# A change to a kernel

A Trainium2 kernel in raw Bass. Each change is traced through the code before it is run; then its result is given, and at the end why.

## The inputs

From the reference program:

~~~python
D_MODEL = 2048
BATCH = 1
SEQ = 256
DEPTH = 2
HEAD_DIM = 128
N_HEADS = D_MODEL // HEAD_DIM
MIX_WIDTH = N_HEADS * HEAD_DIM
N_SB_HEADS = N_HEADS // 2
N_FOX_HEADS = N_HEADS - N_SB_HEADS
SB_WIDTH = N_SB_HEADS * HEAD_DIM
FOX_WIDTH = N_FOX_HEADS * HEAD_DIM
P_IN = 3 * SB_WIDTH + 4 * FOX_WIDTH + N_FOX_HEADS
D_FF = (11 * D_MODEL) // 4
N_EXPERTS = 8
TOP_K = 2
D_FF_EXPERT = D_MODEL // 2
BLOCK_Q = 128
N_QUERY_CHUNKS = 8
NORM_EPS = 1e-6
kernel_name = "hybrid_stickbreak_fox_moe_trunk"
_drawn_inputs = setup_inputs
def setup_inputs(seed: int = 0) -> dict:
    key = jax.random.key(seed)
    ks = jax.random.split(key, 20)
    n_dense = (DEPTH + 1) // 2
    n_moe = DEPTH // 2
    nrm = jax.random.normal
    f32 = jnp.float32
    def gain(k, shape):
        return 1.0 + 0.02 * nrm(k, shape, f32)
    return {
        "x": nrm(ks[0], (BATCH, SEQ, D_MODEL), f32),
        "attn_norm": gain(ks[1], (DEPTH, D_MODEL)),
        "w_in": nrm(ks[2], (DEPTH, D_MODEL, P_IN), f32) * D_MODEL ** -0.5,
        "b_forget": 0.1 * nrm(ks[3], (DEPTH, N_FOX_HEADS), f32),
        "fox_q_norm": gain(ks[4], (DEPTH, HEAD_DIM)),
        "fox_k_norm": gain(ks[5], (DEPTH, HEAD_DIM)),
        "sb_out_norm": gain(ks[6], (DEPTH, SB_WIDTH)),
        "fox_out_norm": gain(ks[7], (DEPTH, FOX_WIDTH)),
        "w_out": nrm(ks[8], (DEPTH, MIX_WIDTH, D_MODEL), f32) * MIX_WIDTH ** -0.5,
        "ffn_norm": gain(ks[9], (DEPTH, D_MODEL)),
        "dense_w_gate": nrm(ks[10], (n_dense, D_MODEL, D_FF), f32) * D_MODEL ** -0.5,
        "dense_w_up": nrm(ks[11], (n_dense, D_MODEL, D_FF), f32) * D_MODEL ** -0.5,
        "dense_w_down": nrm(ks[12], (n_dense, D_FF, D_MODEL), f32) * D_FF ** -0.5,
        "router_w": nrm(ks[13], (n_moe, D_MODEL, N_EXPERTS), f32) * D_MODEL ** -0.5,
        "moe_w_gate": nrm(ks[14], (n_moe, N_EXPERTS, D_MODEL, D_FF_EXPERT), f32) * D_MODEL ** -0.5,
        "moe_w_up": nrm(ks[15], (n_moe, N_EXPERTS, D_MODEL, D_FF_EXPERT), f32) * D_MODEL ** -0.5,
        "moe_w_down": nrm(ks[16], (n_moe, N_EXPERTS, D_FF_EXPERT, D_MODEL), f32) * D_FF_EXPERT ** -0.5,
        "final_norm": gain(ks[17], (D_MODEL,)),
    }
def setup_inputs(seed=0):
    import zlib
    import numpy as np
    out = dict(_drawn_inputs(seed))
    spreads = {}
    factors = {'fox_q_norm': 7.249, 'fox_k_norm': 4.584, 'fox_out_norm': 2.913, 'final_norm': 2.826}
    for name, (base, spread) in spreads.items():
        noise = np.random.default_rng([zlib.crc32(name.encode()), seed]).standard_normal(out[name].shape)
        drawn = base * np.exp(spread * noise) if base else spread * noise
        out[name] = __import__('jax').numpy.asarray(drawn.astype(out[name].dtype))
    for name, factor in factors.items():
        out[name] = (out[name] * factor).astype(out[name].dtype)
    return out
~~~

## The kernel

This version passes the check below. Parts that the changes do not touch are left out, as marked.

~~~python
from contextlib import ExitStack
import concourse.bass as bass
from concourse import mybir
F32 = mybir.dt.float32
F32R = mybir.dt.float32r
U32 = mybir.dt.uint32
ALU = mybir.AluOpType
ACT = mybir.ActivationFunctionType
AX = mybir.AxisListType
P = 128
COLS = 512
BLOCKS = 2
# ... lines 13 to 25 left out
    def up(self):
        self.n += 1
        return self.n if self.i is None else self.i * self.per + self.n
# ... lines 29 to 37 left out
def trunk(nc, x, attn_norm, w_in, b_forget, fox_q_norm, fox_k_norm, sb_out_norm, fox_out_norm, w_out,
          ffn_norm, dense_w_gate, dense_w_up, dense_w_down, router_w, moe_w_gate, moe_w_up, moe_w_down,
          final_norm, out):
    D = x.shape[2]
    DEPTH = w_in.shape[0]
    CH = D // P
    HEADS = sb_out_norm.shape[1] // P
    W = sb_out_norm.shape[1]
    EXPERTS = router_w.shape[2]
# ... lines 47 to 49 left out
    NCOL = D // COLS
    GC = COLS // P
# ... lines 52 to 74 left out
    UP_UNITS, DOWN_UNITS = JOB_UNITS, GC // UNIT_CHUNKS
# ... lines 76 to 90 left out
    MAX_PASSES = EXPERTS + (2 * BLOCKS * P - EXPERTS) // P
    TABLE = 16
# ... lines 93 to 107 left out
    with ExitStack() as ctx:
        def sb(name, shape, dt=F32):
            return ctx.enter_context(nc.sbuf_tensor(name, shape, dt))
        def sem(name):
            return ctx.enter_context(nc.semaphore(name))
# ... lines 113 to 118 left out
        o_hi = sb("o_hi", [P, CH, BLOCKS * P], F32R)
        o_lo = sb("o_lo", [P, CH, BLOCKS * P], F32R)
# ... lines 121 to 126 left out
        nat = sb("nat", [P, 4, BLOCKS, COLS])
# ... lines 128 to 152 left out
        ss, rr, xx, tt = (sm[:, 2 * n:2 * n + 2] for n in range(4))
        hss, hr, hx, ht = (sm[:, 8 + 8 * n:16 + 8 * n] for n in range(4))
        sums = sm[:, 56:56 + BLOCKS * NCOL].rearrange("p (b c) -> p b c", b=BLOCKS)
# ... lines 156 to 179 left out
        hits = ob[:].rearrange("p a n -> p (a n)")[:, 0:TABLE * EXPERTS].rearrange("p (t e) -> p t e", t=TABLE)
        table_f = sb("table_f", [P, TABLE])
        table = sb("table", [P, TABLE + 1], mybir.dt.int32)
        flat = lambda t: t[:].rearrange("p c n -> p (c n)")
        x_hi, x_lo = (flat(t)[:, 0:D].rearrange("p (c n) -> p c n", c=CH) for t in (a_hi, a_lo))
# ... lines 185 to 199 stand in the diff
        X = ctx.enter_context(nc.psum_tensor("X", [P, 4, COLS], F32))
        accs = acc[:].rearrange("p a b n -> p (a b) n")
        loaded = [sem(f"loaded{s}") for s in range(RAW_SLOTS)]
        hi_ready = sem("hi_ready")
        lo_ready = sem("lo_ready")
# ... lines 205 to 209 left out
        fin_in = sem("fin_in")
        stored = sem("stored")
# ... lines 212 to 217 left out
        sq_cols = sem("sq_cols")
        ss_sum = sem("ss_sum")
        ss_ready = sem("ss_ready")
        r_ready = sem("r_ready")
        rr_ready = sem("rr_ready")
# ... lines 223 to 274 left out
        n_ready = sem("n_ready")
        rows_out = sem("rows_out")
        last_out = sem("last_out")
        spare_in = sem("spare_in")
        transfer_may = sem("transfer_may")
        pick_ready = sem("pick_ready")
# ... lines 281 to 287 stand in the diff
        turned_lo = sem("turned_lo")
        slot_ready = sem("slot_ready")
        hT_ps = sem("hT_ps")
        hT_hi = sem("hT_hi")
        hT_ready = sem("hT_ready")
        act_own = sem("act_own")
        dve_own = sem("dve_own")
# ... lines 295 to 317 left out
        def _(sp_):
            def load(tile, src, per=0, i=None):
                slot = tile % RAW_SLOTS
                if i is not None or tile >= RAW_SLOTS:
                    u = TILE_UNITS * (tile - RAW_SLOTS) + TILE_UNITS - 1
                    low_ready(sp_, u, TILE_UNITS * per, i)
                sp_.dma_start(raw[:, slot].rearrange("p u c n -> p (u c) n"),
                              src.rearrange("(c p) n -> p c n", p=P)).then_inc(loaded[slot], 16)
            def load_wide(tile, w, col, per=0, i=None):
                for t in range(CH // GC):
                    load(tile + t, w[t * COLS:(t + 1) * COLS, col], per, i)
            for b in range(BLOCKS):
                sp_.dma_start(h[:, b, :], x[0, b * P:(b + 1) * P, :]).then_inc(x_in[b], 16)
            for layer in range(DEPTH):
                tile = layer_start[layer] // TILE_UNITS
                for j, (_, _, col) in enumerate(jobs):
                    if layer == 0 and j == 0:
                        load(0, w_in[0, 0:COLS, col:col + COLS])
                        sp_.wait_ge(small_in, 16 * N_SMALL)
# ... lines 337 to 339 left out
                    if j == DECAY_OUT:
                        sp_.wait_ge(decay_ready, layer + 1)
                        sp_.dma_start(decay_dram[layer], ncT[:]).then_inc(decay_out, 16)
                    if j in BIAS_IN:
                        quad = BIAS_IN[j]
                        n = 2 * layer + quad - 2
                        sp_.wait_ge(decay_out, 16 * (layer + 1))
                        if n:
                            sp_.wait_ge(m_ready, 2 * n)
                        rows_ = decay_dram[layer:layer + 1, QUAD * (quad - 2):QUAD * (quad - 1), :]
                        sp_.dma_start(fx_bias[:, :, 0:P], rows_[:, :, 0:P].broadcast_to([P, QUAD, P])).then_inc(bias_in, 16)
                        sp_.dma_start(fx_bias[:, :, P:PW], rows_.broadcast_to([P, QUAD, BLOCKS * P])).then_inc(bias_in, 16)
                    load_wide(tile + j * CH // GC, w_in[layer], slice(col, col + COLS))
                for n, (c, u) in enumerate(out_units):
                    if layer == DEPTH - 1 and n == len(out_units) // 2:
                        sp_.wait_ge(qkT_ps, 4 * DEPTH)
                        sp_.dma_start(gain_row, ffn_norm[1:2, :].broadcast_to([P, D])).then_inc(row_in, 16)
# ... lines 357 to 362 left out
                if layer == 0:
# ... lines 364 to 366 left out
                    with sp_.Fori(0, GROUPS[0] - 1) as i:
                        load_wide(tile, wu, bass.ts(i, COLS), per_group, i)
                        load_wide(tile + CH // GC, wg, bass.ds(i * COLS + COLS, COLS), per_group, i)
                        for c in range(NCOL):
                            load(tile + 2 * CH // GC + c, wd[bass.ts(i, COLS), c * COLS:(c + 1) * COLS],
# ... lines 372 to 374 left out
                    load_wide(tile, wu, slice(last * COLS, (last + 1) * COLS))
                    for c in range(NCOL):
                        load(tile + CH // GC + c, wd[last * COLS:(last + 1) * COLS, c * COLS:(c + 1) * COLS])
                else:
                    wg, wu, wd = moe_w_gate[0], moe_w_up[0], moe_w_down[0]
                    load_wide(tile, wg[0], slice(0, COLS))
                    tile += CH // GC
                    sp_.wait_ge(rows_out, 16 * NCOL)
                    for half, t in enumerate(fin):
                        sp_.dma_start(t, final_norm.rearrange("(a n) -> a n", a=1)[:, half * (D // 2):(half + 1) * (D // 2)]
                                      .broadcast_to([P, D // 2])).then_inc(fin_in, 16)
                    sp_.wait_ge(table_ready, 1)
                    passes = sp_.value_load(table[0:1, TABLE:TABLE + 1], min_val=EXPERTS, max_val=MAX_PASSES)
                    def after_gate(e, i):
                        t = tile
                        for half in range(HALVES):
                            col = slice(half * COLS, (half + 1) * COLS)
                            if half:
# ... lines 393 to 396 left out
                        for n, (c, k) in enumerate(down_units):
                            if n % TILE_UNITS == 0:
                                r = k * UNIT_CHUNKS * P
                                load(t, wd[e][r:r + COLS, c * COLS:(c + 1) * COLS], PASS_TILES, i)
                                t += 1
                        return t
                    with sp_.Fori(0, passes - 1) as i:
                        e = sp_.value_load(table[0:1, bass.ds(i, 1)], min_val=0, max_val=EXPERTS - 1)
                        t = after_gate(e, i)
                        e = sp_.value_load(table[0:1, bass.ds(i + 1, 1)], min_val=0, max_val=EXPERTS - 1)
                        load_wide(t, wg[e], slice(0, COLS), PASS_TILES, i)
                    t = after_gate(e, passes - 1)
                    for n in range((LEAD + TILE_UNITS - 1) // TILE_UNITS):
                        low_ready(sp_, TILE_UNITS * (t + n - RAW_SLOTS) + TILE_UNITS - 1, PASS_UNITS, passes - 1)
# ... lines 411 to 421 stand in the diff
            pool.memset(ident[:], 0.0).then_inc(pool_own, 1)
            pool.memset(ones[:], 1.0).then_inc(pool_own, 1)
            pool.memset(sb_off[:], 0.0).then_inc(pool_own, 1)
            pool.memset(fx_neg[:], 0.0).then_inc(pool_own, 1)
            pool.memset(epsc[:], EPS).then_inc(pool_own, 1)
# ... lines 427 to 433 left out
            for at in (0, 2 * P):
                pool.affine_select(out=sb_off[:, at:at + P], in_=sb_off[:, at:at + P], compare_op=ALU.is_gt,
                                   fill=-1.0, base=0, pattern=[[1, P]], channel_multiplier=-1).then_inc(consts, 1)
                pool.affine_select(out=fx_neg[:, at:at + P], in_=fx_neg[:, at:at + P], compare_op=ALU.is_ge,
# ... lines 438 to 444 left out
            with pool.Fori(0, M0 // 8) as i:
                low_parts(POOL_UNIT, 8, i)
                low_parts(4 + POOL_UNIT, 8, i)
            for n, cols in enumerate(Y_COLS):
                spare = slice(EXPERTS * P, MAX_PASSES * P)
# ... lines 450 to 456 stand in the diff
                           allow_small_or_imprecise_dtypes=True).then_inc(pool_own, 1)
            for q in range(NCOL):
                pool.wait_ge(n_ready, q + 1)
                pool.dma_start(tokens_dram[:, q * COLS:(q + 1) * COLS].rearrange("(b p) n -> p b n", p=P), n_rows[q])\
                    .then_inc(rows_out, 16)
            def gather_rows(n, per=0, i=None):
                pool.wait_ge(slot_ready, lin(n + 1, per, i))
                if i is None:
                    pool.wait_ge(rows_out, 16 * NCOL)
                else:
                    pool.wait_ge(turned_ps, lin(4 * n, 4 * per, i))
                    pool.sem_inc(transfer_may, 1)
                pool.indirect_dma_start(x_rows[:], None, tokens_dram[:], bass.IndirectOffsetOnAxis(slot_token[:, 0:1], 0))\
                    .then_inc(gathered, 16)
            def y_done(jobs_, i):
                for s in range(2):
# ... lines 473 to 479 stand in the diff
            with pool.Fori(0, passes - 1) as i:
                gather_rows(1, 1, i)
                y_done((3, 3), i)
                store_y(0, i, rows_out)
                y_done((4, 3), i)
                store_y(1, i, rows_out)
                y_done((4, 4), i)
# ... lines 487 to 497 stand in the diff
            y_done((4, 3), last)
            store_y(1, last, rows_out)
# ... lines 500 to 508 stand in the diff
            own = Own()
            def split_hi(u, per=0, i=None):
                slot = u % SPLIT_SLOTS
                tile = u // TILE_UNITS
                if u % TILE_UNITS == 0:
# ... lines 514 to 517 left out
                nc.scalar.activation(w_hi[:, slot], raw[:, tile % RAW_SLOTS, u % TILE_UNITS], ACT.Copy)\
                  .then_inc(hi_ready, 1)
            def rsqrt_guess(y, s, n, scale, signal):
                nc.scalar.activation(y, s, ACT.Ln, bias=epsc[:, 0:1], scale=scale).then_inc(act_own, 1)
                act.wait_ge(act_own, own.up())
                nc.scalar.activation(y, y, ACT.Exp, scale=-0.5).then_inc(signal, 1)
            def by_token(dst, src, func, scale, signal):
                for b in range(BLOCKS):
                    ins = nc.scalar.activation(dst[:, b], src[:, b], func, scale=scale[:, b:b + 1])
# ... lines 527 to 541 left out
            def square_cols(n, c):
                h_ready(act, n, c)
                if squared[0]:
                    act.wait_ge(sq_cols, squared[0])
                squared[0] += 1
                for b in range(BLOCKS):
                    ins = nc.scalar.activation(eg[:, b], h[:, b, c * COLS:(c + 1) * COLS], ACT.Square,
                                               accum_out=sums[:, b, c:c + 1])
                ins.then_inc(sq_cols, 1)
            def norm_guess(n):
                act.wait_ge(ss_sum, n)
                rsqrt_guess(rr, ss, 2, 1.0 / D, ss_ready)
            def input_hi(n, quarter):
                act.wait_ge(xnT_ps, 4 * n + quarter + 1)
                for k in range(4 * quarter, 4 * quarter + 4):
                    g = (NG_ATT if n % 2 == 0 else NG_FFN) + (n // 2) * CH + k
                    bank = 2 * (quarter % 2) + (k % 4) // 2
                    nc.scalar.activation(a_hi[:, k, :], X[:, bank, (k % 2) * 256:(k % 2) * 256 + 256], ACT.Copy,
                                         scale=gain[:, g:g + 1]).then_inc(a_hi_ready, 1)
            nc.scalar.preload_act_table_set("natural_log_exp_and_others")
            for src, at, n in ((attn_norm, NG_ATT, CH), (ffn_norm, NG_FFN, CH), (sb_out_norm, NG_HEAD, HEADS),
                               (fox_out_norm, NG_HEAD + DEPTH * HEADS, HEADS)):
                act.dma_start(rows[at:at + DEPTH * n, :], src.rearrange("l (c p) -> (l c) p", p=P)).then_inc(small_in, 16)
# ... lines 565 to 569 left out
            for layer in range(DEPTH):
                L = layer
                U0 = layer_start[layer]
                if layer == 0:
# ... lines 574 to 581 left out
                    for b in range(BLOCKS):
                        nc.scalar.activation(scr[:, 0:D], h[:, b, :], ACT.Square, accum_out=ss[:, b:b + 1])\
                          .then_inc(act_own, 1)
                        act.wait_ge(act_own, own.up())
                    rsqrt_guess(rr, ss, 2, 1.0 / D, ss_ready)
                for u in range(ATT_UNITS):
# ... lines 588 to 593 left out
                    if layer == 0 and u == JOB_UNITS - 3:
                        act.wait_ge(thin_in, 16 * (DEPTH + 1))
                        nc.scalar.activation(thin_hi[:], thin, ACT.Copy).then_inc(thin_h, 1)
                    if u == F_AT + 1:
                        act.wait_ge(f_x, L + 1)
                        nc.scalar.activation(fl, fz, ACT.Abs).then_inc(act_own, 1)
                        act.wait_ge(act_own, own.up())
                        nc.scalar.activation(fl, fl, ACT.Exp, scale=-1.0).then_inc(act_own, 1)
                        act.wait_ge(act_own, own.up())
                        nc.scalar.activation(fl, fl, ACT.Ln, bias=1.0).then_inc(f_ln, 1)
                    if j < NJ and last:
                        quad, what, _ = jobs[j]
                        pair = acc[:, j % 2]
                        use = att_uses[layer] + j // 2 + 1
                        if what == "q":
                            act.wait_ge(used, U0 + u + 1)
                            act.wait_ge(rr_ready, 2 * L + 1)
# ... lines 611 to 628 left out
                    for name, q, p in steps.get(u, ()):
                        nq, np_ = 4 * L + q, 8 * L + 2 * q + p
                        fx = q >= 2
                        if name == "qk":
                            act.wait_ge(qkT_ps, nq + 1)
                            nc.scalar.activation(qT[:], X[:, 0:2].rearrange("p a (h n) -> p (a h) n", h=2), ACT.Copy,
                                                 scale=gq[:, L:L + 1] if fx else 1.0).then_inc(qT_ready, 1)
                        elif name == "scores" and not fx:
                            zp = X[:, 0:2, 0:PW]
                            act.wait_ge(z_ps, np_ + 1)
                            nc.scalar.activation(zs, zp, ACT.Copy, scale=SCALE).then_inc(z_scaled, 1)
                            nc.scalar.activation(t1, zp, ACT.Abs, scale=SCALE).then_inc(act_own, 1)
                            act.wait_ge(act_own, own.up())
                            nc.scalar.activation(t1, t1, ACT.Exp, scale=-1.0).then_inc(act_own, 1)
                            act.wait_ge(act_own, own.up())
                            nc.scalar.activation(t1, t1, ACT.Ln, bias=1.0).then_inc(z_ln, 1)
                        elif name == "scores":
                            act.wait_ge(m_ready, 4 * L + 2 * (q - 2) + p + 1)
                            for a in range(2):
                                for s, e, n in ((0, P, 0), (P, PW, 1)):
                                    ins = nc.scalar.activation(sp[:, a, s:e], zs[:, a, s:e], ACT.Exp,
                                                               bias=nm[:, 2 * a + n:2 * a + n + 1],
                                                               accum_out=lsum[:, 2 * n + a:2 * n + a + 1])
# ... lines 652 to 655 left out
                        elif name == "second":
                            act.wait_ge(pT_ps, 4 * L + 2 * (q - 2) + p + 1)
                            nc.scalar.activation(wT[:], X[:, 2:4, 0:PW], ACT.Copy).then_inc(w_ready, 1)
# ... lines 659 to 661 left out
                        elif name == "turn":
                            act.wait_ge(oT_ps, np_ + 1)
                            for a in range(2):
                                hd = 4 * q + 2 * p + a
                                g = head_gain(L, hd)
                                nc.scalar.activation(
                                    o_hi[:, hd, :].rearrange("p (b n) -> p b n", b=2),
                                    X[:, 1].rearrange("p (b a n) -> p a b n", b=2, a=2)[:, a], ACT.Copy,
                                    scale=gain[:, g:g + 1]).then_inc(oT_hi, 1)
# ... lines 671 to 673 left out
                def gate_exp(end, i=None):
                    if i is not None:
                        act.wait_ge(free[1], lin(A0 + 1, 3, i))
                    act.wait_ge(used, lin(end, GROUP_UNITS, i))
                    by_token(eg, acc[:, 0], ACT.Exp, nrr, g_exp)
                    by_token(silu, acc[:, 0], ACT.Copy, rr, free[0])
                def hidden_hi(n, per=0, i=None):
                    act.wait_ge(hT_ps, lin(G0 + n + 1, per, i))
                    nc.scalar.activation(o_hi[:, 0:GC].rearrange("p c n -> p (c n)"),
                                         X[:, 0:2].rearrange("p a n -> p (a n)"), ACT.Copy).then_inc(hT_hi, 1)
# ... lines 684 to 686 left out
                act.wait_ge(rr_ready, 2 * L + 2)
# ... lines 688 to 707 left out
            def turned_high(n, per=0, i=None):
                act.wait_ge(turned_ps, lin(n + 1, per, i))
                nc.scalar.activation(x_hi[:, n % 4 * 4:n % 4 * 4 + 4].rearrange("p c n -> p (c n)"),
                                     X[:, 2 + n % 2], ACT.Copy).then_inc(turned_hi, 1)
# ... lines 712 to 714 left out
            passes = act.value_load(table[0:1, TABLE:TABLE + 1], min_val=EXPERTS, max_val=MAX_PASSES)
            with act.Fori(0, passes) as i:
                for u in range(PASS_UNITS):
                    split_hi(M0 + u + LEAD, PASS_UNITS, i)
                    if u < DOWN0 and u % (2 * UP_UNITS) == UP_UNITS - 1:
                        half = u // (2 * UP_UNITS)
                        act.wait_ge(used, lin(M0 + u + 1, PASS_UNITS, i))
                        act.wait_ge(slot_ready, i + 1)
                        act.wait_ge(free[0], lin(ffn_uses[1] - 2 + 3 * half, 4, i))
                        nc.scalar.activation(eg[:, 0], accs[:, 2 * half], ACT.Exp, scale=slot_nrr).then_inc(g_exp, 1)
                    if u < DOWN0 and u % (2 * UP_UNITS) == UP_UNITS + 1:
                        half = u // (2 * UP_UNITS)
                        act.wait_ge(e_bounded, lin(half + 1, HALVES, i))
                        nc.scalar.activation(eg[:, 1], eg[:, 0], ACT.Ln, bias=1.0).then_inc(e_ln, 1)
                    if u < DOWN0 and u % (2 * UP_UNITS) == UP_UNITS + 2:
                        half = u // (2 * UP_UNITS)
                        act.wait_ge(e_ln, lin(half + 1, HALVES, i))
                        nc.scalar.activation(eg[:, 1], eg[:, 1], ACT.Exp, scale=-1.0).then_inc(guess_ready, 1)
                    if u in turn_at:
                        act.wait_ge(hT_ps, lin(GROUPS[0] + turn_at[u] + 1, HALVES, i))
                        nc.scalar.activation(hT_h[:, turn_at[u] * GC:turn_at[u] * GC + GC].rearrange("p c n -> p (c n)"),
                                             X[:, 0], ACT.Copy).then_inc(hT_hi, 1)
                    if u in down_end:
                        c = down_end[u]
                        act.wait_ge(used, lin(M0 + u + 1, PASS_UNITS, i))
                        if c == 0:
                            act.wait_ge(rows_out, lin(16 * NCOL, 48, i))
                        nc.scalar.activation(y_out[:, c * COLS:(c + 1) * COLS], accs[:, c], ACT.Copy)\
                          .then_inc(free[c % 2], 1)
                    if u in turn_x_at:
# ... lines 745 to 757 stand in the diff
            def split_lo(u, per=0, i=None):
                if pools(u):
                    return
                slot = u % SPLIT_SLOTS
                dve.wait_ge(hi_ready, lin(u + 1, per, i))
                nc.vector.tensor_tensor(w_lo[:, slot], raw[:, (u // TILE_UNITS) % RAW_SLOTS, u % TILE_UNITS],
                                        w_hi[:, slot].bitcast(F32), ALU.subtract).then_inc(lo_ready, 1)
            def refine(y, s, x_, t_, scale, guessed, value):
                nc.vector.tensor_scalar(x_, s, scale, EPS, ALU.mult, ALU.add).then_inc(dve_own, 1)
                own.up()
                dve.wait_ge(guessed, value)
                nc.vector.tensor_tensor(t_, y, y, ALU.mult).then_inc(dve_own, 1)
                dve.wait_ge(dve_own, own.up())
                nc.vector.tensor_tensor(t_, t_, x_, ALU.mult).then_inc(dve_own, 1)
                dve.wait_ge(dve_own, own.up())
                nc.vector.tensor_scalar(t_, t_, -0.5, 1.5, ALU.mult, ALU.add).then_inc(dve_own, 1)
                dve.wait_ge(dve_own, own.up())
                nc.vector.tensor_tensor(y, y, t_, ALU.mult).then_inc(dve_own, 1)
                dve.wait_ge(dve_own, own.up())
            def input_lo(n, quarter):
                for k in range(4 * quarter, 4 * quarter + 4):
# ... lines 779 to 781 left out
                    nc.vector.scalar_tensor_tensor(
                        out=a_lo[:, k, :], in0=X[:, bank, (k % 2) * 256:(k % 2) * 256 + 256],
                        scalar=gain[:, g:g + 1], in1=a_hi[:, k, :].bitcast(F32), op0=ALU.mult,
                        op1=ALU.subtract).then_inc(a_ready, 1)
            def at_end(n, u):
                if u in SPLIT_AT_END:
# ... lines 788 to 795 stand in the diff
                refine(rr, ss, xx, tt, 1.0 / D, ss_ready, n + 1)
                for b in range(BLOCKS):
                    nc.vector.tensor_scalar(rr8[:, b], ones[:, 0:HEADS], rr[:, b:b + 1], None, ALU.mult)
                nc.vector.tensor_scalar(nrr, rr, -1.0, None, ALU.mult).then_inc(rr_ready, 1)
            def at_start(n, u):
# ... lines 801 to 804 left out
            def wide(ap, n):
                return ap.rearrange("p (n o) -> p n o", o=1).broadcast_to([P, n, P])
            def add_to_h(c, s, end):
                dve.wait_ge(used, end)
                nc.vector.tensor_tensor(h[:, :, c * COLS:(c + 1) * COLS], h[:, :, c * COLS:(c + 1) * COLS],
                                        acc[:, s], ALU.add).then_inc(free[s], 1)
            def gained(q):
# ... lines 812 to 814 left out
                cols = slice(q * COLS, (q + 1) * COLS)
                nc.vector.tensor_tensor(n_rows[q], h[:, :, cols], gain_row[:, cols].rearrange("p (o n) -> p o n", o=1)
                                        .broadcast_to([P, BLOCKS, COLS]), ALU.mult).then_inc(n_ready, 1)
            for layer in range(DEPTH):
                L = layer
                U0 = layer_start[layer]
                if L == 0:
# ... lines 822 to 825 left out
                    nc.vector.tensor_scalar(gq[:], gain[:, NG_QK:NG_QK + 2], SCALE, None, ALU.mult)
# ... lines 827 to 829 left out
                for u in range(ATT_UNITS):
# ... lines 831 to 838 left out
                    if u == F_AT:
# ... lines 840 to 843 left out
                        nc.vector.tensor_tensor(fl, X[0:HEADS, 0, 0:BLOCKS * P], fc, ALU.mult).then_inc(dve_own, 1)
                        dve.wait_ge(dve_own, own.up())
                        nc.vector.tensor_scalar(fz, fl, bf[:, L:L + 1], None, ALU.add)
                        nc.vector.tensor_scalar(fm, fl, bf[:, L:L + 1], 0.0, ALU.add, ALU.min).then_inc(f_x, 1)
                    if u == F_AT + 2:
                        dve.wait_ge(f_ln, L + 1)
                        nc.vector.tensor_tensor_scan(fc, fm, fl, 0.0, ALU.add, ALU.subtract).then_inc(f_log, 1)
# ... lines 851 to 853 left out
                        nc.vector.tensor_scalar(ncT[:], fc, -1.0, None, ALU.mult).then_inc(decay_ready, 1)
# ... lines 855 to 858 left out
                    if j < NJ and last:
                        quad, what, _ = jobs[j]
# ... lines 861 to 871 left out
                        if what == "g":
                            dve.wait_ge(g_exp, gexp[L] + quad - 1)
                            nc.vector.tensor_scalar(g_nat, eg[:], 1.0, None, ALU.add).then_inc(free[j % 2], 1)
# ... lines 875 to 879 left out
                    if 0 < j <= NJ and u % JOB_UNITS == 0 and jobs[j - 1][0] >= 2 and jobs[j - 1][1] in "qk":
# ... lines 881 to 885 left out
                        nc.vector.tensor_tensor(v, v, wide(kr, 8), ALU.mult).then_inc(q_done if what == "q" else k_done, 1)
                    for name, q, p in steps.get(u, ()):
# ... lines 888 to 905 left out
                        elif name == "scores" and not fx:
                            dve.wait_ge(z_scaled, 4 * L + 2 * q + p + 1)
                            dve.wait_ge(z_ln, 4 * L + 2 * q + p + 1)
                            nc.vector.scalar_tensor_tensor(out=sp[:], in0=zs, scalar=0.0, in1=t1, op0=ALU.max,
                                                           op1=ALU.add).then_inc(dve_own, 1)
# ... lines 911 to 940 left out
                        elif name == "values":
                            po = X[:, 0].rearrange("p (g n) -> p g n", n=P)
                            dve.wait_ge(o_ps, np_ + 1)
                            if fx:
# ... lines 945 to 947 left out
                                nc.vector.tensor_tensor(ob[:], po, wide(rl, 4), ALU.mult).then_inc(dve_own, 1)
# ... lines 949 to 1044 left out
            dve.wait_ge(rr_ready, 4)
# ... lines 1046 to 1048 left out
            nc.vector.tensor_tensor(tt, rr, nrr, ALU.mult).then_inc(dve_own, 1)
# ... lines 1050 to 1074 left out
            nc.vector.tensor_tensor(both_e, first, second, ALU.add).then_inc(chosen, 1)
            dve.wait_ge(rt_exp, 1)
            nc.vector.tensor_tensor(gt1[:, :, 0:1], eq[:, :, 0:1], eq[:, :, 1:2], ALU.add).then_inc(dve_own, 1)
# ... lines 1078 to 1092 left out
            nc.vector.tensor_tensor_scan(last_pass, n_pass, off_e, 0.0, ALU.add, ALU.add).then_inc(dve_own, 1)
# ... lines 1094 to 1096 left out
            nc.vector.tensor_scalar(off_e, off_e, float(P), -1.0, ALU.mult, ALU.add).then_inc(dve_own, 1)
# ... lines 1098 to 1103 left out
            nc.vector.tensor_tensor(second, second, where, ALU.mult).then_inc(dve_own, 1)
            dve.wait_ge(dve_own, own.up())
            nc.vector.reduce_sum(pos[:, 0:2], first, AX.X)
            nc.vector.reduce_sum(pos[:, 2:4], second, AX.X).then_inc(dve_own, 1)
# ... lines 1108 to 1114 left out
            def next_slots(n, per=0, i=None):
                dve.wait_ge(pick_ready, lin(n + 1, per, i))
                nc.vector.tensor_scalar(pos, pos, -float(P), None, ALU.add).then_inc(dve_own, 1)
# ... lines 1118 to 1124 left out
            def turned_low(n, per=0, i=None):
                dve.wait_ge(turned_hi, lin(n + 1, per, i))
                at = slice(n % 4 * 4, n % 4 * 4 + 4)
# ... lines 1128 to 1136 left out
            nc.vector.tensor_tensor(hits, last_pass.rearrange("p (o e) -> p o e", o=1).broadcast_to([P, TABLE, EXPERTS]),
                                    count[:, 0:TABLE].rearrange("p (t o) -> p t o", o=1)
                                    .broadcast_to([P, TABLE, EXPERTS]), ALU.is_le).then_inc(dve_own, 1)
            dve.wait_ge(dve_own, own.up())
            nc.vector.reduce_sum(table_f[:], hits, AX.X).then_inc(dve_own, 1)
# ... lines 1142 to 1148 left out
            passes = dve.value_load(table[0:1, TABLE:TABLE + 1], min_val=EXPERTS, max_val=MAX_PASSES)
            with dve.Fori(0, passes) as i:
                own.enter(i, OWN_DVE_PASS)
                for u in range(PASS_UNITS):
                    split_lo(M0 + u + LEAD, PASS_UNITS, i)
                    half, step = u // (2 * UP_UNITS), u % (2 * UP_UNITS) - (UP_UNITS - 1)
                    if u < DOWN0 and step == 0:
                        dve.wait_ge(g_exp, lin(gexp[1] + 2 + half + 1, HALVES, i))
                        nc.vector.tensor_scalar(eg[:, 0], eg[:, 0], E_MAX, None, ALU.min).then_inc(e_bounded, 1)
                    if u < DOWN0 and step in (4, 5):
                        if step == 4:
                            dve.wait_ge(guess_ready, lin(half + 1, HALVES, i))
                            nc.vector.scalar_tensor_tensor(out=eg[:, 0], in0=eg[:, 0], scalar=1.0, in1=eg[:, 1],
                                                           op0=ALU.add, op1=ALU.mult).then_inc(dve_own, 1)
                        else:
                            dve.wait_ge(dve_own, own.now())
                            nc.vector.scalar_tensor_tensor(out=eg[:, 0], in0=eg[:, 0], scalar=2.0, in1=eg[:, 1],
                                                           op0=ALU.subtract, op1=ALU.mult).then_inc(dve_own, 1)
                        own.up()
                    if u < DOWN0 and step == 5:
                        dve.wait_ge(dve_own, own.now())
                        nc.vector.tensor_tensor(silu1, accs[:, 2 * half], eg[:, 0], ALU.mult).then_inc(free[0], 1)
                    if u < DOWN0 and u % (2 * UP_UNITS) == 2 * UP_UNITS - 1:
                        half = u // (2 * UP_UNITS)
                        dve.wait_ge(used, lin(M0 + u + 1, PASS_UNITS, i))
                        dve.wait_ge(free[0], lin(ffn_uses[1] + half + 1, 4, i))
                        dve.wait_ge(slot_ready, i + 1)
                        nc.vector.scalar_tensor_tensor(out=hid1, in0=accs[:, 2 * half + 1], scalar=slot_gate, in1=silu1,
                                                       op0=ALU.mult, op1=ALU.mult).then_inc(free[1], 1)
                    if u in turn_at:
                        dve.wait_ge(hT_hi, lin(GROUPS[0] + turn_at[u] + 1, HALVES, i))
                        at = slice(turn_at[u] * GC, turn_at[u] * GC + GC)
                        nc.vector.tensor_tensor(hT_l[:, at].rearrange("p c n -> p (c n)"), X[:, 0],
                                                hT_h[:, at].rearrange("p c n -> p (c n)").bitcast(F32),
# ... lines 1183 to 1186 left out
                    if u == 2 * UP_UNITS + 5:
                        next_slots(1, 1, i)
                        own.up()
                    if u == slots_read:
                        read_slots(1, 1, i)
# ... lines 1192 to 1210 stand in the diff
                slot = u % SPLIT_SLOTS
                low_ready(pe, u, per, i)
                for c in range(UNIT_CHUNKS):
                    for b in range(BLOCKS):
                        hi = lhs_hi[:, k0 + c, b * P:(b + 1) * P]
# ... lines 1216 to 1222 left out
            def turn_input(n, quarter):
# ... lines 1224 to 1226 left out
                for k in range(4):
                    for b in range(BLOCKS):
                        bank = 2 * (quarter % 2) + k // 2
                        at = (k % 2) * 256 + b * P
                        col = (4 * quarter + k) * P
                        ins = nc.tensor.transpose(X[:, bank, at:at + P], h[:, b, col:col + P], ident[:])
# ... lines 1233 to 1249 left out
            for layer in range(DEPTH):
                L = layer
                U0 = layer_start[layer]
                for u in range(ATT_UNITS):
# ... lines 1254 to 1274 left out
                    if JOB_UNITS <= u < F_AT:
# ... lines 1276 to 1279 left out
                        if u == F_AT - 1:
                            pe.wait_ge(rr_ready, 2 * L + 1)
# ... lines 1282 to 1291 left out
                    for name, q, p in steps.get(u, ()):
                        nq, np_ = 4 * L + q, 8 * L + 2 * q + p
                        fx = q >= 2
                        if name == "qk":
# ... lines 1296 to 1306 left out
                            for n, v in enumerate((q_nat, k_nat)):
                                for hd in range(QUAD):
                                    for b in range(BLOCKS):
                                        at = (hd % 2) * 256 + b * P
# ... lines 1311 to 1376 left out
                def turn_hidden(n, per=0, i=None):
# ... lines 1378 to 1380 left out
                    for c in range(GC):
                        for b in range(BLOCKS):
                            at = (c % 2) * 256 + b * P
# ... lines 1384 to 1459 left out
            passes = pe.value_load(table[0:1, TABLE:TABLE + 1], min_val=EXPERTS, max_val=MAX_PASSES)
# ... lines 1461 to 1506 left out
~~~

## The check

Each version is built for the chip and then run in the instruction-level simulator with its race detector on. The run must end, and the outputs must be finite and agree with the reference within bounds. A version can fail by a data race, a semaphore race, a deadlock, NaN or inf, wrong values, a read of memory that it has not written, or a refusal by the build. The simulator fills memory that was never written with NaN and refuses most reads of bytes that still belong to an earlier tile.

## Change 1, to the kernel above

~~~diff
--- before.py
+++ after.py
@@ -185,15 +185,17 @@
         hT_h, hT_l = (flat(t)[:, D:D + F_EXP].rearrange("p (c n) -> p c n", n=P) for t in (a_hi, a_lo))
         y_out = nat[:, 0:2].rearrange("p a b n -> p (a b n)")
         x_rows = scr
-        back = [flat(t).bitcast(F32).rearrange("p (b j n) -> p b j n", b=BLOCKS, j=2) for t in (o_hi, o_lo)]
-        back = [back[0], back[1][:, :, :, 0:COLS], back[1][:, :, :, COLS:2 * COLS]]
+        back = [[flat(t).bitcast(F32)[:, at:to].rearrange("p (b n) -> p b n", b=BLOCKS) for t in (o_hi, o_lo)]
+                for at, to in ((0, 6 * COLS), (6 * COLS, 8 * COLS))]
+        h_gained = nat[:].rearrange("p a b n -> p (a b n)").rearrange("p (b n) -> p b n", b=BLOCKS)
         fin = [t[:].rearrange("p h n -> p (h n)") for t in (qT, kT)]
         gain_row = nat[:, 0:2].rearrange("p a b n -> p (a b n)")
         n_rows = [nat[:, 2], nat[:, 3]] + [t.rearrange("p (b n) -> p b n", b=BLOCKS) for t in fin]
         ncT = sb("ncT", [HEADS, BLOCKS * P])
         decay_dram = nc.dram_tensor("decay_dram", [DEPTH, HEADS, BLOCKS * P], F32)
         tokens_dram = nc.dram_tensor("tokens_dram", [BLOCKS * P, D], F32)
-        Y_COLS = (slice(0, 2 * COLS), slice(2 * COLS, 3 * COLS), slice(3 * COLS, D))
+        Y_COLS = (slice(0, 3 * COLS), slice(3 * COLS, D))
+        STORES = ((0, slice(0, 2 * COLS)), (0, slice(2 * COLS, 3 * COLS)), (1, slice(3 * COLS, D)))
         slots_dram = [nc.dram_tensor(f"slots_dram{n}", [MAX_PASSES * P, c.stop - c.start], F32)
                       for n, c in enumerate(Y_COLS)]
         acc = ctx.enter_context(nc.psum_tensor("acc", [P, 2, BLOCKS, COLS], F32))
@@ -281,7 +283,9 @@
         gates_ready = sem("gates_ready")
         slots_ps = sem("slots_ps")
         gathered = sem("gathered")
-        returned = [sem(f"returned{n}") for n in range(3)]
+        returned = [[sem(f"returned{n}_{j}") for j in range(2)] for n in range(2)]
+        s_ready = sem("s_ready")
+        fin_gained = sem("fin_gained")
         h_added = sem("h_added")
         turned_ps = sem("turned_ps")
         turned_hi = sem("turned_hi")
@@ -411,11 +415,11 @@
                         sp_.dma_start(raw[:, (t + n) % RAW_SLOTS, 0, 0, 0:8], wd[0][0:P, 0:8])\
                            .then_inc(loaded[(t + n) % RAW_SLOTS], 16)
             sp_.wait_ge(free[1], passes * 4 + ffn_uses[1])
-            sp_.dma_start(slots_dram[2][bass.ds((passes - 1) * P, P), :], y_out[:, 3 * COLS:D]).then_inc(last_out, 16)
-            for b in range(BLOCKS):
-                for n, half in enumerate((slice(0, D // 2), slice(D // 2, D))):
-                    sp_.wait_ge(r_ready, 1 + 2 * b + n)
-                    sp_.dma_start(out[0, b * P:(b + 1) * P, half], h[:, b, half]).then_inc(stored, 16)
+            sp_.dma_start(slots_dram[1][bass.ds((passes - 1) * P, P), :], y_out[:, 3 * COLS:D]).then_inc(last_out, 16)
+            for n, half in enumerate((slice(0, D // 2), slice(D // 2, D))):
+                for b, scaled in enumerate((r_ready, s_ready)):
+                    sp_.wait_ge(scaled, 1 + n)
+                    sp_.dma_start(out[0, b * P:(b + 1) * P, half], h_gained[:, b, half]).then_inc(stored, 16)
             sp_.wait_ge(stored, 16 * 2 * BLOCKS)
         @block.gpsimd
         def _(pool):
@@ -450,7 +454,7 @@
                 pool.dma_start(slots_dram[n][spare, :], moe_w_down[0, 0][0:(MAX_PASSES - EXPERTS) * P, cols])\
                     .then_inc(spare_in, 16)
             pool.wait_ge(w_ready, 8 * DEPTH)
-            pool.wait_ge(spare_in, 48)
+            pool.wait_ge(spare_in, 32)
             nc.gpsimd.iota(count, pattern=[[1, P]], base=0, channel_multiplier=0,
                            allow_small_or_imprecise_dtypes=True).then_inc(pool_own, 1)
             nc.gpsimd.iota(token, pattern=[[P, BLOCKS]], base=0, channel_multiplier=1,
@@ -473,7 +477,10 @@
                     pool.wait_ge(free[s], lin(ffn_uses[1] + jobs_[s], 4, i))
                 pool.sem_inc(transfer_may, 1)
             def store_y(n, i, done):
-                pool.dma_start(slots_dram[n][bass.ds(i * P, P), :], y_out[:, Y_COLS[n]]).then_inc(done, 16)
+                to, cols = STORES[n]
+                at = cols.start - Y_COLS[to].start
+                pool.dma_start(slots_dram[to][bass.ds(i * P, P), at:at + cols.stop - cols.start], y_out[:, cols])\
+                    .then_inc(done, 16)
             gather_rows(0)
             pool.wait_ge(table_ready, 1)
             passes = pool.value_load(table[0:1, TABLE:TABLE + 1], min_val=EXPERTS, max_val=MAX_PASSES)
@@ -487,11 +494,11 @@
                 store_y(2, i, rows_out)
             last = passes - 1
             def return_rows(n):
-                for b in range(BLOCKS):
-                    for j in range(2):
-                        pool.indirect_dma_start(back[n][:, b, j], None, slots_dram[n][:],
+                for j in range(2):
+                    for b in range(BLOCKS):
+                        pool.indirect_dma_start(back[n][j][:, b], None, slots_dram[n][:],
                                                 bass.IndirectOffsetOnAxis(home[:, 2 * j + b:2 * j + b + 1], 0))\
-                            .then_inc(returned[n], 16)
+                            .then_inc(returned[n][j], 16)
             gather_rows(1, 1, last)
             y_done((3, 3), last)
             store_y(0, last, rows_out)
@@ -500,9 +507,8 @@
             pool.wait_ge(rows_out, last * 48 + 16 * (NCOL + 2))
             pool.sem_inc(transfer_may, 1)
             return_rows(0)
+            pool.wait_ge(last_out, 16)
             return_rows(1)
-            pool.wait_ge(last_out, 16)
-            return_rows(2)
         N_CONSTS = 7
         @block.scalar
         def _(act):
@@ -745,13 +751,20 @@
                         turned_high(4 + turn_x_at[u], 4, i)
             for n, cols in enumerate(Y_COLS):
                 act.wait_ge(h_added, n + 1)
-                if n:
-                    act.wait_ge(sq_cols, NCOL * 3 + n)
                 for b in range(BLOCKS):
-                    junk = X[:, 2 * b:2 * b + 2].rearrange("p a n -> p (a n)")[:, 0:cols.stop - cols.start]
-                    ins = nc.scalar.activation(junk, h[:, b, cols], ACT.Square, accum_out=sums[:, b, n:n + 1])
-                ins.then_inc(sq_cols, 1)
+                    if n + b:
+                        act.wait_ge(act_own, own.n)
+                    end = n == len(Y_COLS) - 1 and b == BLOCKS - 1
+                    nc.scalar.activation(X[:].rearrange("p a n -> p (a n)")[:, 0:cols.stop - cols.start], h[:, b, cols],
+                                         ACT.Square, accum_out=sums[:, b, n:n + 1]).then_inc(sq_cols if end else act_own, 1)
+                    if not end:
+                        own.up()
             norm_guess(4)
+            act.wait_ge(rr_ready, 5)
+            act.wait_ge(fin_gained, 2)
+            for half in (slice(0, D // 2), slice(D // 2, D)):
+                nc.scalar.activation(h_gained[:, 1, half], h_gained[:, 1, half], ACT.Copy, scale=rr[:, 1:2])\
+                  .then_inc(s_ready, 1)
         @block.vector
         def _(dve):
             own = Own()
@@ -788,8 +801,8 @@
                     input_lo(n, SPLIT_AT_END[u])
             def one_over_rms(n):
                 if n:
-                    dve.wait_ge(sq_cols, NCOL * n if n < 4 else NCOL * 3 + len(Y_COLS))
-                    nc.vector.reduce_sum(ss, sums if n < 4 else sums[:, :, 0:3], AX.X).then_inc(ss_sum, 1)
+                    dve.wait_ge(sq_cols, NCOL * n if n < 4 else NCOL * 3 + 1)
+                    nc.vector.reduce_sum(ss, sums if n < 4 else sums[:, :, 0:2], AX.X).then_inc(ss_sum, 1)
                     dve.wait_ge(ss_sum, n)
                 else:
                     dve.wait_ge(ss_ready, 1)
@@ -1192,19 +1205,30 @@
                     if u in turn_x_at:
                         turned_low(4 + turn_x_at[u], 4, i)
                 own.leave(passes)
+            def gained_out(half, at, to):
+                gain_out = fin[half][:, at - half * (D // 2):to - half * (D // 2)]
+                return nc.vector.tensor_tensor(h_gained[:, :, at:to], h[:, :, at:to],
+                                               gain_out.rearrange("p (o n) -> p o n", o=1).broadcast_to([P, BLOCKS, to - at]),
+                                               ALU.mult)
+            dve.wait_ge(fin_in, 32)
             for n, cols in enumerate(Y_COLS):
-                dve.wait_ge(returned[n], 64)
                 for j in range(2):
+                    dve.wait_ge(returned[n][j], 32)
                     if j:
                         dve.wait_ge(dve_own, own.up())
-                    ins = nc.vector.tensor_tensor(h[:, :, cols], h[:, :, cols], back[n][:, :, j], ALU.add)
-                    ins.then_inc(dve_own if j == 0 else h_added, 1)
+                    nc.vector.tensor_tensor(h[:, :, cols], h[:, :, cols], back[n][j], ALU.add)\
+                      .then_inc(dve_own if j == 0 else h_added, 1)
+                dve.wait_ge(h_added, n + 1)
+                if n == 0:
+                    gained_out(0, 0, D // 2)
+                    gained_out(1, D // 2, cols.stop).then_inc(fin_gained, 1)
+                else:
+                    gained_out(1, cols.start, cols.stop).then_inc(fin_gained, 1)
             one_over_rms(4)
-            dve.wait_ge(fin_in, 32)
-            for b in range(BLOCKS):
-                for half in (slice(0, D // 2), slice(D // 2, D)):
-                    nc.vector.scalar_tensor_tensor(out=h[:, b, half], in0=h[:, b, half], scalar=rr[:, b:b + 1],
-                                                   in1=fin[half.start // (D // 2)], op0=ALU.mult, op1=ALU.mult).then_inc(r_ready, 1)
+            dve.wait_ge(fin_gained, 2)
+            for half in (slice(0, D // 2), slice(D // 2, D)):
+                nc.vector.tensor_scalar(h_gained[:, 0, half], h_gained[:, 0, half], rr[:, 0:1], None, ALU.mult)\
+                  .then_inc(r_ready, 1)
         @block.tensor
         def _(pe):
             def products(lhs_hi, lhs_lo, k0, s, first, last, u, per=0, i=None):
~~~

### Trace

1. The diff, in order.
- Aliases: `back` becomes a 2x2 list over o_hi/o_lo; `h_gained` covers all of `nat`; `Y_COLS` has two entries (widths 1536 and 512); `STORES` keeps three column pieces; `slots_dram` becomes two DRAM tensors.
- Semaphores: `returned` becomes 2x2; `s_ready` and `fin_gained` are new.
- SP: the last store goes to `slots_dram[1]`; the output is read from `h_gained`, with `r_ready` for block 0 and `s_ready` for block 1.
- Pool: `spare_in` 48 -> 32; `store_y` goes through `STORES`; two `return_rows`, with `last_out` between them.
- ACT: squares go into X banks 0 to 2, serialised by `act_own`, one `sq_cols` increment; new scaling of block 1.
- DVE: the `one_over_rms(4)` counts; gain multiplied in early; final scaling of block 0.

2. Shapes of `back`. o_hi is [P, 16, 256], so flat it is 4096 fp32 = 8*COLS. Slice 0:3072 splits to [P, 2, 1536]; slice 3072:4096 splits to [P, 2, 512]. `back[n][j][:, b]` is [P, 1536] or [P, 512], matching rows of `slots_dram[0]` and `[1]`. j picks o_hi or o_lo. The pieces do not overlap.

3. Are o_hi and o_lo free when `return_rows(0)` starts? The old pool code issued gathers into o_hi and then into o_lo right after the same `rows_out` wait and `sem_inc`, with nothing in between. The new one reaches o_lo under that same wait.

4. DRAM stores. `store_y(0)`: to=0, at=0, columns 0:1024. `store_y(1)`: to=0, at=2*512-0=1024, columns 1024:1536. `store_y(2)`: to=1, at=1536-1536=0, columns 0:512. SP's last store puts y_out[1536:2048] in `slots_dram[1]`, rows (passes-1)*128, full width. Stores 0 and 1 of one pass may be in flight together, on disjoint columns of the same rows. That is harmless.
MAX_PASSES = 8 + 504//128 = 11, so the spare fill covers rows 1024 to 1407 of both tensors. Two DMAs give 32, and `wait_ge(spare_in, 32)` needs the full sum.

5. Could a gather read a row not yet landed? `rows_out` holds 64 after the token rows, 48 for each looped pass and 32 from the last pass's two stores. The wait is last*48 + 16*6 = last*48 + 96, the full total. With 8 passes, last=7: 336+96 = 432 = 64+336+32. So everything in `slots_dram[0]`, and all of `slots_dram[1]` but the last pass, has landed. `wait_ge(last_out, 16)` stands before `return_rows(1)`. The Trainium skill (DMA page) says only the complete count proves landing, and each of these waits is for one. Closed.

6. `returned[n][j]`: the pool order is j=0 b=0, j=0 b=1, j=1 b=0, j=1 b=1. Each semaphore gets 2*16 = 32, and DVE waits 32. Two DMAs share one semaphore, but only the sum of both is awaited.

7. `h_gained` against `y_out`. `nat` has 4*2*512 = 4096 elements; block 0 of `h_gained` is elements 0:2048, which is exactly `y_out`; block 1 is `nat[:, 2:4]`. Can DVE overwrite y_out bytes still being stored?
- n=0 writes block 0 columns 0:1536. The stores of those bytes counted on `rows_out`, which pool awaited before the gathers that DVE awaits through `returned[0][*]`.
- y_out[1536:2048] may still be read by SP's last DMA or written by ACT during n=0, but `gained_out(1, D // 2, cols.stop)` stops at 1536.
- n=1 writes 1536:2048 after `returned[1][*]`, issued after `last_out`, itself issued after SP's `free[1]` wait.
- Block 1 columns held n_rows 0 and 1, read by DMAs counted in the first 64 of `rows_out`.
Whether a left-out alias such as silu1 or hid1 lies in `nat` is not printed; even so, PE's use of the hidden precedes ACT's y copies and the stores awaited here. No overlap in time appears.

8. The gain operand. half 0: `fin[0][:, 0:1024]`. half 1, n=0: at=1024, to=1536, giving 0:512. half 1, n=1: 1536, 2048, giving 512:1024. The broadcast form is the one `gained` uses, and shapes are [P, 2, width] on all three sides. `dve.wait_ge(fin_in, 32)` now stands before the first read and equals the two SP loads, which sit before SP's pass loop, so no cycle arises.

9. h read-after-write on DVE. j=0 increments `dve_own`, j=1 waits `own.up()`, then increments `h_added`; `wait_ge(h_added, n + 1)` precedes `gained_out`. ACT reads h[:, b, 0:1536] while DVE adds into 1536:2048: disjoint. Both engines merely read h otherwise.

10. `fin_gained`: the n=0 `gained_out(0, 0, D // 2)` carries no increment. Is it covered? The following DVE instruction increments, and a third one after it as well. The Trainium skill (PSUM page) describes VectorE's queue as strict FIFO and an engine-attached increment as firing on completion, and on its DVE page the next unheld op may start early. The uncertain part is thus only whether the earlier op's tail could still be outstanding when `fin_gained` reaches 2. It sits behind two later multiplies, the n=1 adds that waited on DMAs, and the wait on `dve_own` of the n=1 add, which follows it. Closed.

11. ACT squares. The sequence is (n,b) = (0,0), (0,1), (1,0), (1,1). With N the current count: the first does not wait, increments, N+1; the second waits N+1 -> N+2; the third waits N+2 -> N+3; the fourth waits N+3 and increments `sq_cols`. `own.n` is a plain count as the printed ACT pass loop has neither `own.enter` nor a use of `act_own`. `rsqrt_guess` then increments to N+4 and waits `own.up()` = N+4. Consistent.
The junk is 1536 fp32, banks 0 to 2, fp32 output, ScalarE to PSUM: legal dtype, [P, 1536] equal to the input. The former junk, b=0 in banks 0,1 and b=1 in 2,3, already crossed a bank border and touched all four banks behind `h_added`. DVE's last X reads (`turned_low`) precede its `h_added`, and those had waited on ACT and so on PE. No bank conflict.

12. `sq_cols`: 12 before the end, 13 after; the DVE wait is NCOL*3 + 1 = 13. `sums[:, :, 0:2]` holds exactly the columns n=0,1. All four sums are ordered by ACT's own waits. The sum covers 1536+512 = 2048 columns, scaled by 1/D.

13. The final scaling. `rr_ready` is incremented once for each n=0..4, confirmed by `dve.wait_ge(rr_ready, 4)` before the passes; ACT waits 5. That increment is on the `nrr` multiply, after refine's last write of rr was awaited. ACT then writes block 1 with rr[:, 1:2], DVE block 0 with rr[:, 0:1]: disjoint bytes, both behind `fin_gained` 2. Copy with a pointer scale is the form `by_token` uses. Each in-place access has identical input and output patterns.

14. SP: `r_ready` 1, `s_ready` 1, `r_ready` 2, `s_ready` 2, each matching the half and block just scaled; four DMAs give `stored` 64 = 16*2*2. The value is h*gain*rr, equal to the old product up to rounding.

15. Space: no SBUF or PSUM is added. Semaphores grow by 3 in all; the total cannot be formed from printed lines.

16. Weighing. No fault was met. The riskiest new access is DVE writing `h_gained` over `y_out` while stores drain; it is closed by `pool.wait_ge(rows_out, last * 48 + 16 * (NCOL + 2))` for columns below 1536 and `pool.wait_ge(last_out, 16)` for the rest. The forecast is a pass, with residual doubt on unprinted aliases and the semaphore total.

Verdict before the run: it passes the check (chance of passing: 90 in 100).

### Result

The version passed the check. It also gave the right result on a Trainium2 chip.

## Why change 1 passed

A near version deadlocked:

~~~text
DeadlockException: Deadlock detected!
simulate(): machine quiescent with 36 timeline(s) still parked — deadlock:
  core 0 I-10444: parked on SemWait { wait: SyncWait { sync_type: semaphore, id: 170, ant_name: Some("rt_copied"), wait_mode: sem_ge_imm, wait_value: Some(1), wait_reg: None }, receive_overhead_ns: 29 }
  core 0 I-2565: parked on SemWait { wait: SyncWait { sync_type: semaphore, id: 172, ant_name: Some("rt_max"), wait_mode: sem_ge_imm, wait_value: Some(1), wait_reg: None }, receive_overhead_ns: 8 }
[cut]
~~~

From that version to this one:

~~~diff
--- before.py
+++ after.py
@@ -455,5 +455,5 @@
                     .then_inc(spare_in, 16)
             pool.wait_ge(w_ready, 8 * DEPTH)
-            pool.wait_ge(spare_in, 48)
+            pool.wait_ge(spare_in, 32)
             nc.gpsimd.iota(count, pattern=[[1, P]], base=0, channel_multiplier=0,
                            allow_small_or_imprecise_dtypes=True).then_inc(pool_own, 1)
~~~

The easiest place to break was the count on `spare_in`. `Y_COLS` shrank from three slices to two, and the loop `for n, cols in enumerate(Y_COLS)` issues one DMA with `.then_inc(spare_in, 16)` per slice. Two DMAs give 32, and `pool.wait_ge(spare_in, 32)` asks for exactly that. The rule comes from the code's counts, together with the DMA skill page: each DMA adds 16, and only the full count means that the data has landed.

The near version differs only in waiting for 48. Nothing else printed raises `spare_in`, so Pool stops there. It never issues the `count` and `token` iotas, the stores into `tokens_dram`, or the gathers. The message shows 36 timelines parked, among them waits on `rt_copied` and `rt_max` for 1. It does not show the `spare_in` wait in its uncut part. The path from Pool's stop to those two semaphores runs through left-out lines, so it is likely rather than shown. In the kernel before the change, three slices gave 48 and matched.

The reused `nat` bytes are kept safe by two waits on Pool: the one on `rows_out` stands before `return_rows(0)`, and `pool.wait_ge(last_out, 16)` stands before `return_rows(1)`. DVE awaits the gathers of each call before it writes the matching columns. No run shown removes these.

The trace in hindsight. The forecast was right. Step 4 decided it: two DMAs give 32 and the wait asks for 32. Recounts hold: 11 passes at most, `rows_out` 432 for 8 passes, `sq_cols` 13, `stored` 64, three more semaphores. Step 7 left open aliases in `nat` that are not printed, and step 15 left the semaphore total open. The build and the clean simulator run settle the total and show no race on those aliases in that run. Step 10 leans on in-order completion behind an increment on a later DVE multiply; the simulator pass does not settle that for the chip in general, and the chip run gave the right result.

To carry over. When a change shortens a list that drives a loop of DMAs, recount every semaphore raised in that loop and set each wait for all of its increments to the new sum: 16 times the new number of DMAs where, as here, each DMA adds 16 and nothing else raises the semaphore.
